# A change to a kernel

A Trainium2 kernel in raw Bass. Each change is traced through the code before it is run; then its result is given, and at the end why.

## The inputs

From the reference program:

~~~python
D_MODEL = 1024
BATCH = 1
SEQ = 512
DEPTH = 1
DEC_BATCH = 1
DEC_SEQ = 64
PAST_LEN = 256
CHUNK = 64
GLA_HEADS = 4
GLA_DK = 64
GLA_DV = 128
GLA_LOWRANK = 16
GLA_TAU = 16.0
GLA_BLOCK = 16
ATT_HEADS = 8
ATT_KV_HEADS = 2
ATT_HD = 64
IDX_HEADS = 4
IDX_DIM = 64
TOPK_MAX = 256
D_FF = 2816
EPS = 1e-6
GLA_QK = GLA_HEADS * GLA_DK
GLA_V = GLA_HEADS * GLA_DV
ATT_Q = ATT_HEADS * ATT_HD
ATT_KV = ATT_KV_HEADS * ATT_HD
MIX_WIDTH = GLA_V + ATT_Q
IN_WIDTH = 2 * GLA_QK + GLA_V + GLA_LOWRANK + GLA_V + ATT_Q + 2 * ATT_KV + IDX_HEADS * IDX_DIM + IDX_DIM + IDX_HEADS
kernel_name = 'hybrid_gla_dsa_macaron_stream_step'
_drawn_inputs = setup_inputs
def setup_inputs(seed: int = 0) -> dict:
    key = jax.random.key(seed)
    ks = iter(jax.random.split(key, 40))
    f32 = jnp.float32
    def nrm(shape, scale):
        return jax.random.normal(next(ks), shape, f32) * scale
    def gain(shape):
        return 1.0 + 0.02 * jax.random.normal(next(ks), shape, f32)
    D = D_MODEL
    return {
        'x_prompt': nrm((BATCH, SEQ, D), 1.0),
        'x_sample': nrm((DEC_BATCH, DEC_SEQ, D), 1.0),
        'c_prompt': nrm((BATCH, D), 1.0),
        'c_sample': nrm((DEC_BATCH, D), 1.0),
        'cache_k': nrm((DEPTH, DEC_BATCH, PAST_LEN, ATT_KV_HEADS, ATT_HD), 1.0),
        'cache_v': nrm((DEPTH, DEC_BATCH, PAST_LEN, ATT_KV_HEADS, ATT_HD), 1.0),
        'cache_idx_k': nrm((DEPTH, DEC_BATCH, PAST_LEN, IDX_DIM), 1.0),
        'state_gla': nrm((DEPTH, DEC_BATCH, GLA_HEADS, GLA_DK, GLA_DV), 0.5),
        'w_ada': nrm((DEPTH, D, 9 * D), 0.5 * D ** -0.5),
        'b_ada': nrm((DEPTH, 9 * D), 0.02),
        'g_ffn1': gain((DEPTH, D)),
        'w1_gate': nrm((DEPTH, D, D_FF), D ** -0.5),
        'w1_up': nrm((DEPTH, D, D_FF), D ** -0.5),
        'w1_down': nrm((DEPTH, D_FF, D), D_FF ** -0.5),
        'g_mix': gain((DEPTH, D)),
        'w_in': nrm((DEPTH, D, IN_WIDTH), D ** -0.5),
        'w_a2': nrm((DEPTH, GLA_LOWRANK, GLA_QK), GLA_LOWRANK ** -0.5),
        'b_a': nrm((DEPTH, GLA_QK), 0.1),
        'g_gla': gain((DEPTH, GLA_DV)),
        'g_q': gain((DEPTH, ATT_HD)),
        'g_k': gain((DEPTH, ATT_HD)),
        'w_out': nrm((DEPTH, MIX_WIDTH, D), MIX_WIDTH ** -0.5),
        'g_ffn2': gain((DEPTH, D)),
        'w2_gate': nrm((DEPTH, D, D_FF), D ** -0.5),
        'w2_up': nrm((DEPTH, D, D_FF), D ** -0.5),
        'w2_down': nrm((DEPTH, D_FF, D), D_FF ** -0.5),
        'g_out': gain((DEPTH, D)),
    }
def setup_inputs(seed=0):
    import zlib
    import numpy as np
    out = dict(_drawn_inputs(seed))
    spreads = {}
    factors = {'cache_k': 23.844,
     'state_gla': 3.783,
     'g_ffn1': 8.0,
     'g_gla': 179.603,
     'g_q': 200.0,
     'g_k': 25.048,
     'g_ffn2': 22.531,
     'g_out': 21.742,
     'cache_v': 8.0,
     'cache_idx_k': 6.005}
    for name, (base, spread) in spreads.items():
        noise = np.random.default_rng([zlib.crc32(name.encode()), seed]).standard_normal(out[name].shape)
        drawn = base * np.exp(spread * noise) if base else spread * noise
        out[name] = __import__('jax').numpy.asarray(drawn.astype(out[name].dtype))
    for name, factor in factors.items():
        out[name] = (out[name] * factor).astype(out[name].dtype)
    return out
~~~

## The kernel

This version passes the check below. Parts that the changes do not touch are left out, as marked.

~~~python
from contextlib import ExitStack
import numpy as np
import concourse.bass as bass
from concourse import mybir
ALU = mybir.AluOpType
ACT = mybir.ActivationFunctionType
F32 = mybir.dt.float32
F32R = mybir.dt.float32r
I32 = mybir.dt.int32
P = 128
D = 1024
KD = D // P
DFF = 2816
NF = DFF // P
NPROMPT = 512
NSAMPLE = 64
T = NPROMPT + NSAMPLE
HALF = T // 2
PAST = 256
LSAMPLE = PAST + NSAMPLE
CREDIT = 2
SPARE = 2
GLA_HEADS, GLA_DK, GLA_DV, LOWRANK, GBLOCK = 4, 64, 128, 16, 16
TAU = 16.0
HEADS, KV_HEADS, HD = 8, 2, 64
PER_KV = HEADS // KV_HEADS
IDX_HEADS = 4
EPS = 1e-6
TOPK_PROMPT = min(256, NPROMPT // 4)
TOPK_SAMPLE = min(256, LSAMPLE // 4)
INADMISSIBLE = -3.0e38
TAKEN = -3.4e38
DROPPED = -1.0e30
IQ, IK, GA, AK, AV, AQ, GQ, GK, GV, GR = 0, 2, 3, 4, 5, 6, 10, 12, 14, 18
NZ = 22
BESIDE = (9 * KD - 2 * KD) // 2
MIXER_LOADS = 16 * 7
DOWN_PARTS = ((0, 6), (6, 5), (11, 6), (17, 5))
TILES = [(P * i, P, P * (i + 1), TOPK_PROMPT // 8) for i in range(4)] + [(NPROMPT, NSAMPLE, LSAMPLE, TOPK_SAMPLE // 8)]
SAMPLE = 4
CONST_AT = {}
# ... lines 42 to 44 left out
NCONST = sum(w for _, w in CONST_AT.values())
def program(nc, I, O):
    with ExitStack() as ctx:
        at = [-(-nc.sbuf_base // 64) * 64]
        def place(name, shape, dt=F32, offset=None):
            size = 4 * int(np.prod(shape[1:]))
            if offset is None:
                offset = at[0]
                at[0] += -(-size // 32) * 32
            return nc.alloc_sbuf_tensor_at(name, list(shape), dt, offset=offset)
        x = place("x", [P, KD, T])
        mod = place("mod", [P, 9 * KD, 2])
# ... lines 57 to 62 left out
        sumsq = place("sumsq", [P, T])
        rstd = place("rstd", [P, T])
        tmp_a = place("tmp_a", [P, 2, T])
        tmp_b = place("tmp_b", [P, 2, T])
# ... lines 67 to 77 left out
        g_hi = place("g_hi", [P, NF, T], F32R)
        g_lo = place("g_lo", [P, NF, T], F32R)
# ... lines 80 to 108 left out
        after = at[0]
# ... lines 110 to 124 left out
        def c(name, rows=P):
            a, w = CONST_AT[name]
            return const[0:rows, a:a + w]
# ... lines 128 to 134 left out
        acc = ctx.enter_context(nc.psum_tensor("acc", [P, 4, 512], F32))
        aux = ctx.enter_context(nc.psum_tensor("aux", [P, 4, 512], F32))
        def sem(name):
            return ctx.enter_context(nc.semaphore(name))
        def accumulator(b):
            return acc[:, 2 * b:2 * b + 2, 0:HALF]
        def wide(b):
            return aux[:, 2 * b:2 * b + 2, 0:HALF]
        unused_products = aux[:, 2:4, :]
        def halves(ap):
            return ap.rearrange("p (a n) -> p a n", a=2)
        small_in, x_in, mixer_in = sem("small_in"), sem("x_in"), sem("mixer_in")
        units_in = [sem(f"units_in{n}") for n in range(KD // 2)]
        rows_in = [sem(f"rows_in{n}") for n in range(KD // 2)]
        cond_in, start_step = sem("cond_in"), sem("start_step")
        raw_in = [sem(f"raw_in{n}") for n in range(2)]
        ada_in = [sem(f"ada_in{n}") for n in range(2)]
        rounded, split, used = sem("rounded"), sem("split"), sem("used")
        cond_ready, cond_all_ready, start_sum, ada_step, ada_kept = (
            sem(n) for n in ("cond_ready", "cond_all_ready", "start_sum", "ada_step", "ada_kept"))
        mod_ready = sem("mod_ready")
        consts_ready, sq_ready, sumsq_ready, ss_ready, rms_ready, rstd_ready, scaled_even, scaled_odd, shifted, h_rounded, h_ready = (
            sem(n) for n in ("consts_ready", "sq_ready", "sumsq_ready", "ss_ready", "rms_ready", "rstd_ready",
                             "scaled_even", "scaled_odd", "shifted", "h_rounded", "h_ready"))
        silu_ready, g_full, g_rounded, g_ready, x_part, x_added, square_made = (
            sem(n) for n in ("silu_ready", "g_full", "g_rounded", "g_ready", "x_part", "x_added", "square_made"))
        z_ready, mix_rounded, mix_ready = sem("z_ready"), sem("mix_rounded"), sem("mix_ready")
        iw_made, iw_ready, logit_made, relu_ready, logit_used = (
            sem(n) for n in ("iw_made", "iw_ready", "logit_made", "relu_ready", "logit_used"))
        top_found, top_taken, tick = sem("top_found"), sem("top_taken"), sem("tick")
        za_made, log_ready, decay_ready, exp_ready, gla_in_ready = (
            sem(n) for n in ("za_made", "log_ready", "decay_ready", "exp_ready", "gla_in_ready"))
        qk_sq, qk_ss, qk_rms, qk_rstd, qk_wide, qk_ready = (
            sem(n) for n in ("qk_sq", "qk_ss", "qk_rms", "qk_rstd", "qk_wide", "qk_ready"))
# ... lines 169 to 182 left out
        SLOTS = len(TILES) * HEADS
        STEPS = T // GBLOCK
        def gla_steps(m):
            return [2 * m, 2 * m + 1] if m < 4 else [m + 4] if m + 4 < STEPS + 3 else []
        def state_slot(n):
            return (n + n // (NPROMPT // GBLOCK)) % 9
        def first_free(n):
            return n - 7 + n // (NPROMPT // GBLOCK)
        block = ctx.enter_context(nc.Block())
        @block.sync
        def _(sp):
            def load(u, slot, source, nk=KD):
                sp.wait_ge(split, u + 1)
                sp.dma_start(raw[:, slot, 0:nk, :], source.rearrange("p (k n) -> p k n", k=nk)).then_inc(raw_in[slot], 16)
            def load_pair(p):
                for j in range(2):
                    sp.wait_ge(ada_step, p * 4 + (2 * j - 2 + SPARE))
                    sp.dma_start(ada[:, j, :], I["w_ada_rows"][p * 2 + (KD + j)]).then_inc(ada_in[j], 16)
            def load_ffn(n, first, down_first):
                w_gate, w_up, w_down = I[f"w{n}_gate"], I[f"w{n}_up"], I[f"w{n}_down"]
                with sp.Fori(0, NF) as f:
# ... lines 204 to 207 left out
                with sp.Fori(0, KD // 2) as i:
# ... lines 209 to 211 left out
                    if n == 1:
                        load_pair(i + NF)
            sp.dma_start(cond[:, :, :], I["cond"]).then_inc(cond_in, 16)
            sp.dma_start(cond_all[:, :, :].rearrange("p s k -> p (s k)"), I["cond_row"].to_broadcast([P, 2 * D])).then_inc(cond_in, 16)
            sp.dma_start(mod[:, :, :], I["b_ada"]).then_inc(small_in, 16)
            sp.dma_start(gains[:, :, :], I["gains"]).then_inc(small_in, 16)
            for n in range(KD // 2):
# ... lines 219 to 223 left out
                if n == 1:
                    sp.dma_start(x[:, :, :], I["x"]).then_inc(x_in, 16)
            load_ffn(1, FFN1, DOWN1)
            with sp.Fori(0, 2) as i:
# ... lines 228 to 253 left out
            for k in range(KD):
                sp.wait_ge(y_ready, k + 1)
                sp.dma_start(O["yT"][:, k, :], tmp_a[:, k % 2, :] if k % 4 < 2 else tmp_b[:, k % 2, :]).then_inc(y_stored[k % 4], 16)
            for n in range(4):
                sp.wait_ge(y_stored[n], 16 * KD // 4)
            sp.wait_ge(stored, 16 * 5)
        @block.gpsimd
        def _(pool):
            pool.sem_inc(split, CREDIT)
            pool.memset(ones[:, :], 1.0).then_inc(consts_ready, 1)
            pool.memset(eps, EPS).then_inc(consts_ready, 1)
            def low_half(u, slot, nk=KD):
                pool.wait_ge(rounded, u + 1)
                pool.tensor_tensor(w_lo[:, slot, 0:nk, :], raw[:, slot, 0:nk, :], w_hi[:, slot, 0:nk, :].bitcast(F32),
                                   ALU.subtract).then_inc(split, 1)
            def ahead(first, down_first, next_size):
                with pool.Fori(0, NF // 2 - 1) as i:
                    for s in range(4):
# ... lines 272 to 279 left out
                for s in range(2 if next_size else 0):
                    low_half(down_first + 4 * KD + s, s, next_size)
            def paired(first, count):
                with pool.Fori(0, count // 2) as i:
                    for s in range(2):
                        low_half(i * 2 + (first + s), s)
            def scale_odd(n):
                pool.wait_ge(rstd_ready, n + 1)
                for k in range(1, KD, 2):
                    if k > 1:
                        pool.wait_ge(shifted, KD * n + k - 1)
                    pool.tensor_tensor(tmp_a[:, 1, :], x[:, k, :], rstd[:, :], ALU.mult).then_inc(scaled_odd, 1)
            for s in range(2):
                low_half(s, s)
            scale_odd(0)
            ahead(FFN1, DOWN1, KD)
            scale_odd(1)
            paired(Z0 + 2, NZ)
            pool.wait_ge(z_ready, NZ + SPARE)
            pool.wait_ge(split, WOUT + 2 + CREDIT)
            for r in range(2):
                if r:
                    pool.wait_ge(q_zero, 1)
                rows = slice(GLA_DK * (1 - r), GLA_DK * (2 - r))
                pool.memset(q_half[rows, :, r, :], 0.0).then_inc(q_zero, 1)
            pool.wait_ge(q_zero, 2)
            pool.wait_ge(mixer_in, MIXER_LOADS)
            for i, (t0, nt, _, _) in enumerate(TILES):
                for half in range(nt // (4 * GBLOCK)):
                    blocks = slice(4 * half, 4 * half + 4)
                    pool.wait_ge(tok_ready, i + 1)
                    if i:
                        pool.wait_ge(u_made, 8 * i - 4 + 4 * half)
                    pool.tensor_tensor(
                        k_block[0:nt, blocks, :],
# ... lines 315 to 321 left out
        def _(act):
            steps = [0]
            for s in (z_ready, silu_ready):
                act.sem_inc(s, SPARE)
            def settle(ins):
                steps[0] += 1
                ins.then_inc(act_step, 1)
                act.wait_ge(act_step, steps[0])
            def round_unit(n, u, slot, nk=KD):
                act.wait_ge(raw_in[slot], n)
                act.wait_ge(used, u + 1)
                act.activation(w_hi[:, slot, 0:nk, :], raw[:, slot, 0:nk, :], ACT.Copy).then_inc(rounded, 1)
            def round_next(u, slot, nk=KD):
                round_unit(16 * (u // 2 + 1), u, slot, nk)
            def norm(n, shift_at):
                act.wait_ge(ss_ready, n + 1)
                act.activation(halves(rstd[:, :]), aux[:, 0:2, 0:HALF], ACT.Sqrt, bias=eps, scale=1.0 / D).then_inc(rms_ready, 1)
                act.wait_ge(mod_ready, 1 + n)
                for k in range(KD):
                    act.wait_ge(scaled_odd if k % 2 else scaled_even, KD // 2 * n + k // 2 + 1)
                    if KD * n + k >= 2:
                        act.wait_ge(h_ready, KD * n + k - 1)
                    for s, cols in enumerate((slice(0, NPROMPT), slice(NPROMPT, T))):
                        ins = act.activation(tmp_b[:, k % 2, cols], tmp_a[:, k % 2, cols], ACT.Identity,
                                             bias=mod[:, shift_at + k, s:s + 1], scale=scale[:, k, s:s + 1])
                    ins.then_inc(shifted, 1)
                    if k % 2:
                        act.wait_ge(shifted, KD * n + k + 1)
                        act.activation(h_hi[:, k, :], tmp_b[:, 1, :], ACT.Copy).then_inc(h_rounded, 1)
            def ffn(n, first, down_first, next_size):
                done = NF * (n - 1)
                def silu(f):
                    act.wait_ge(used, f * 2 + (first + 1 + CREDIT))
                    act.wait_ge(g_full, f + (done + SPARE))
                    act.activation(halves(tmp_a[:, 0, :]), accumulator(0), ACT.Silu).then_inc(silu_ready, 1)
                act.preload_act_table(ACT.Silu)
                with act.Fori(0, NF // 2 - 1) as i:
                    for s in range(4):
                        round_unit(i * 32 + (8 * first + 16 * (s // 2) + 32), i * 4 + (first + 2 + s), s % 2)
                        if s % 2 == 0:
                            silu(i * 2 + s // 2)
                for s in range(4):
                    round_next(down_first - 2 + s, s % 2, KD if s < 2 else DOWN_PARTS[s % 2][1])
                    if s % 2 == 0:
                        silu(NF - 2 + s // 2)
                with act.Fori(0, KD // 2 - 1) as i:
                    for q in range(8):
                        round_unit(i * 64 + (8 * down_first + 16 * (q // 2) + 32), i * 8 + (down_first + 2 + q), q % 2,
                                   DOWN_PARTS[q % 2][1])
                for q in range(6):
                    round_next(down_first + 4 * KD - 6 + q, q % 2, DOWN_PARTS[q % 2][1])
                for s in range(2 if next_size else 0):
                    round_next(down_first + 4 * KD + s, s, next_size)
            act.wait_ge(cond_in, 32)
            act.activation(scond[:, :, :], cond[:, :, :], ACT.Silu).then_inc(cond_ready, 1)
            act.activation(cond_all[:, :, :], cond_all[:, :, :], ACT.Silu).then_inc(cond_all_ready, 1)
            act.wait_ge(consts_ready, 2)
            for k in range(KD):
                act.wait_ge(x_in, 16)
                if k >= 2:
                    act.wait_ge(sumsq_ready, k - 1)
                act.activation(tmp_b[:, k % 2, :], x[:, k, :], ACT.Square).then_inc(sq_ready, 1)
            for s in range(2):
                round_next(s, s)
            norm(0, 0)
            ffn(1, FFN1, DOWN1, KD)
            norm(1, 3 * KD)
            def z_pair(i):
                for j in range(2):
                    round_unit(i * 16 + (8 * Z0 + 32), i * 2 + (Z0 + 2 + j), j)
                    act.wait_ge(used, i * 2 + (Z0 + j + 1 + CREDIT))
                    act.activation(halves(z[:, bass.ds(i * 2 + j, 1), :].rearrange("p o n -> p (o n)")), accumulator(j),
                                   ACT.Copy).then_inc(z_ready, 1)
            with act.Fori(0, 2) as i:
                z_pair(i)
            act.wait_ge(iw_made, 1)
# ... lines 398 to 401 left out
            for m in range(4 * IDX_HEADS):
                _, nq, nk, _ = TILES[1 + m // IDX_HEADS]
                act.wait_ge(logit_made, m + 1)
                if m >= 2:
                    act.wait_ge(logit_used, m - 1)
                act.activation(tmp_a[0:nq, m % 2, 0:nk], aux[0:nq, 1 + m % 3, 0:nk], ACT.Relu).then_inc(relu_ready, 1)
            z_pair(2)
            for j in range(2):
# ... lines 410 to 428 left out
            act.wait_ge(v_turned, 1)
            act.activation(v_prompt[:, :, :], aux[:, 0, :].rearrange("p (i n) -> p i n", i=4), ACT.Copy).then_inc(v_ready, 1)
            act.activation(v_sample[0:NSAMPLE, 2, :], aux[0:NSAMPLE, 1, 0:P], ACT.Copy).then_inc(v_ready, 1)
            z_pair(5)
            act.wait_ge(qk_ss, 5)
# ... lines 434 to 439 left out
            def turned_tile(i):
                _, nt, _, _ = TILES[i]
                act.wait_ge(tok_made, i + 1)
                if i >= 2:
                    act.wait_ge(inter_made, 8 * (i - 1))
                if i:
                    act.wait_ge(block_ready, 2 * i)
                act.activation(v_tok[0:nt, i % 2, :], acc[0:nt, 0, :], ACT.Copy)
                act.activation(k_tok[0:nt, :], acc[0:nt, 1, 0:2 * P], ACT.Copy).then_inc(tok_ready, 1)
            def gla_out(i):
                t0, nt, _, _ = TILES[i]
                act.wait_ge(inter_made, min(8 * (i + 1), STEPS))
                for j in range(2):
                    ins = act.activation(z[:, GV + 2 * j:GV + 2 * j + 2, t0:t0 + nt],
                                         acc[:, 2 + j, 0:2 * P].rearrange("p (h n) -> p h n", h=2)[:, :, 0:nt], ACT.Copy)
                ins.then_inc(o_ready, 1)
            def gla_step(n):
                i, b = n // 8, n % 8
                if b == 2 and 1 <= i <= SAMPLE:
                    gla_out(i - 1)
                if b == 4 and i < SAMPLE:
                    turned_tile(i + 1)
                if n == STEPS + 2:
                    gla_out(SAMPLE)
            def turned(m):
                ti, r = m // HEADS, m % PER_KV
                _, nq, nk, _ = TILES[ti]
                act.wait_ge(pT_made, m + 1)
                if m >= PER_KV:
                    act.wait_ge(pv_made, m // PER_KV)
                full, rest = nk // P, nk % P
                src = aux[:, 1, :].rearrange("p (n q) -> p n q", n=4)
                if rest:
                    act.activation(probs_t[0:rest, full, r, 0:nq], src[0:rest, full, 0:nq], ACT.Copy)
                act.activation(probs_t[:, 0:full, r, 0:nq], src[:, 0:full, 0:nq], ACT.Copy).then_inc(pT_ready, 1)
            def gathered(g):
                ti, kv = g // KV_HEADS, g % KV_HEADS
                t0, nq, _, _ = TILES[ti]
                rows = slice(HD * kv, HD * kv + HD)
                act.wait_ge(pv_made, g + 1)
                act.activation(z[rows, AQ:AQ + 4, t0:t0 + nq],
                               aux[rows, 2, :].rearrange("p (r q) -> p r q", r=4)[:, :, 0:nq], ACT.Copy).then_inc(att_ready, 1)
            turned_tile(0)
            for r in range(2):
# ... lines 484 to 512 left out
            act.wait_ge(ss_ready, 4)
            act.activation(halves(rstd[:, :]), aux[:, 0:2, 0:HALF], ACT.Sqrt, bias=eps, scale=1.0 / D).then_inc(rms_ready, 1)
        @block.tensor
        def _(pe):
            pe.sem_inc(used, CREDIT)
            def product(u, slot, b, operand_hi, operand_lo, ks, first=True, last=True, arrives=None):
                pe.wait_ge(split, u + (1 + CREDIT))
                for n, k in enumerate(ks):
                    if arrives:
                        pe.wait_ge(arrives[0], arrives[1] + k + 1)
                    for m, (w, a) in enumerate(((w_hi, operand_hi), (w_hi, operand_lo), (w_lo, operand_hi))):
                        for half in range(2):
                            ins = pe.matmul(acc[:, 2 * b + half, 0:HALF], w[:, slot, n, :],
                                            a[:, k, HALF * half:HALF * (half + 1)],
                                            start=first and n == 0 and m == 0, stop=last and n == len(ks) - 1 and m == 2)
                ins.then_inc(used, 1)
            def mean_square(n):
                pe.wait_ge(sumsq_ready, [8, 16, 24, 32][n])
                for half in range(2):
                    ins = pe.matmul(aux[:, half, 0:HALF], ones[:, :], sumsq[:, HALF * half:HALF * (half + 1)],
                                    start=True, stop=True)
                ins.then_inc(ss_ready, 1)
            def ffn(n, first, down_first):
                done = NF * (n - 1)
                def hidden(f, arrives=None):
                    pe.wait_ge(silu_ready, f + (done + SPARE))
                    product(f * 2 + first, 0, 0, h_hi, h_lo, range(KD), arrives=arrives)
                    pe.wait_ge(g_full, f + (done + SPARE))
                    product(f * 2 + (first + 1), 1, 1, h_hi, h_lo, range(KD))
                hidden(0, (h_ready, 2 * KD * (n - 1)))
                hidden(1)
                with pe.Fori(1, NF // 2) as i:
                    for s in range(2):
                        hidden(i * 2 + s)
                pe.wait_ge(g_ready, NF * n + SPARE)
                with pe.Fori(0, KD // 2) as i:
                    for j in range(2):
                        pe.wait_ge(x_added, i * 2 + (2 * KD * (n - 1) + j - 1 + SPARE))
                        for q, (k0, nk) in enumerate(DOWN_PARTS):
                            product(i * 8 + (down_first + 4 * j + q), q % 2, j, g_hi, g_lo, range(k0, k0 + nk),
                                    q == 0, q == 3)
                mean_square(2 * n - 1)
            pe.wait_ge(cond_ready, 1)
            pe.wait_ge(consts_ready, 2)
            for u in range(KD):
                pe.wait_ge(units_in[u // 2], 16)
                for k in range(KD):
                    ins = pe.matmul(aux[:, 2, 2 * u:2 * u + 2], ada_units[:, u, k, :], scond[:, k, :],
                                    start=(k == 0), stop=(k == KD - 1))
            ins.then_inc(start_sum, 1)
            mean_square(0)
            ffn(1, FFN1, DOWN1)
            def z_pair(i, arrives=None):
                for j in range(2):
                    pe.wait_ge(z_ready, i * 2 + (j - 1 + SPARE))
                    product(i * 2 + (Z0 + j), j, j, h_hi, h_lo, range(KD), arrives=arrives if j == 0 else None)
            for i in range(2):
                z_pair(i, (h_ready, KD) if i == 0 else None)
            pe.wait_ge(z_ready, 4 + SPARE)
            pe.wait_ge(mixer_in, MIXER_LOADS)
# ... lines 573 to 597 left out
            for i in range(4):
                pe.transpose(aux[:, 0, P * i:P * i + P], z[:, AV, P * i:P * i + P], ident)
            pe.transpose(aux[0:NSAMPLE, 1, 0:P], z[:, AV, NPROMPT:T], ident).then_inc(v_turned, 1)
            z_pair(5)
            for j in range(5):
# ... lines 603 to 622 left out
            def turn_tile(i):
                t0, nt, _, _ = TILES[i]
                if i:
                    pe.wait_ge(attn_ready, i)
                for h in range(GLA_HEADS):
                    pe.transpose(acc[0:nt, 0, P * h:P * h + P], z[:, GV + h, t0:t0 + nt], ident)
                for j in range(2):
                    ins = pe.transpose(acc[0:nt, 1, P * j:P * j + P], z[:, GK + j, t0:t0 + nt], ident)
                ins.then_inc(tok_made, 1)
            def tile_scores(i):
                t0, nt, _, _ = TILES[i]
                pe.wait_ge(tok_ready, i + 1)
                for h in range(GLA_HEADS):
                    rows = slice(GLA_DK * (h % 2), GLA_DK * (h % 2) + GLA_DK)
                    ins = pe.matmul(acc[0:nt, h % 2, P * (h // 2):P * (h // 2) + nt], k_dec[rows, h // 2, t0:t0 + nt],
                                    z[rows, GQ + h // 2, t0:t0 + nt], start=True, stop=True)
                ins.then_inc(attn_made, 1)
            def addition(n):
                i, b = n // 8, n % 8
                _, nt, _, _ = TILES[i]
                pe.wait_ge(block_ready, 2 * i + b // 4 + 1)
                if n:
                    pe.wait_ge(s_ready, n)
                for h in range(GLA_HEADS):
                    rows = slice(GLA_DK * (h % 2), GLA_DK * (h % 2) + GLA_DK)
                    ins = pe.matmul(aux[rows, 3, P * (h // 2):P * (h // 2) + P], k_block[0:nt, b, GLA_DK * h:GLA_DK * (h + 1)],
                                    v_tok[0:nt, i % 2, P * h:P * h + P], start=True, stop=True)
                ins.then_inc(u_made, 1)
            def within(i):
                _, nt, _, _ = TILES[i]
                pe.wait_ge(attn_ready, i + 1)
                if i:
                    pe.wait_ge(o_ready, i)
                for h in range(GLA_HEADS):
                    at_h = P * (h % 2)
                    ins = pe.matmul(acc[:, 2 + h // 2, at_h:at_h + nt], v_tok[0:nt, i % 2, P * h:P * h + P],
                                    attn[0:nt, i % 2, h, 0:nt], start=(h % 2 == 0), stop=False, skip_group_check=True)
                if nt < P:
                    ins.then_inc(o_within, 1)
                    pe.wait_ge(o_within, 1)
# ... lines 663 to 676 left out
            def gla_addition(n):
                if n < STEPS:
                    addition(n)
            def gla_step(n):
                i, b = n // 8, n % 8
                if b == 2 and n < STEPS:
                    within(i)
                if 2 <= n < STEPS + 2:
                    from_state(n - 2)
                if b == 3 and i < SAMPLE:
                    turn_tile(i + 1)
                if b == 6 and i < SAMPLE:
                    tile_scores(i + 1)
            def gla_mean_square():
                for h in range(GLA_HEADS):
                    pe.wait_ge(gla_sq, h + 1)
                    for half in range(2):
                        ins = pe.matmul(acc[0:4, half, 0:HALF], gla_sum[:, h, :],
                                        q_half[:, h // 2, h % 2, HALF * half:HALF * (half + 1)], start=(h == 0), stop=(h == 3))
                ins.then_inc(gla_ss, 1)
            def gla_spread_out(h):
                pe.wait_ge(gla_rstd, 1)
                if h >= 2:
                    pe.wait_ge(gla_in_ready, 2 + 2 * (h - 2) + 1)
                for half in range(2):
                    ins = pe.matmul(acc[:, 2 * (h % 2) + half, 0:HALF], gla_spread[0:4, h, :],
                                    rstd[0:4, HALF * half:HALF * (half + 1)], start=True, stop=True)
                ins.then_inc(gla_wide, 1)
            def turn(m):
                _, nq, nk, _ = TILES[m // HEADS]
                pe.wait_ge(p_ready, m + 1)
                if m:
                    pe.wait_ge(pT_ready, m)
                for n in range(-(-nk // P)):
                    w = min(P, nk - P * n)
                    ins = pe.transpose(aux[0:w, 1, P * n:P * n + nq], tmp_a[0:nq, m % 2, P * n:P * n + w],
                                       ident[0:nq, 0:nq])
                ins.then_inc(pT_made, 1)
# ... lines 715 to 736 left out
            def head_scores(m):
                ti, kv, r = m // HEADS, m % HEADS // PER_KV, m % PER_KV
                t0, nq, nk, _ = TILES[ti]
                rows = slice(HD * kv, HD * kv + HD)
                if m:
                    pe.wait_ge(s_biased, m)
                keys = kT_sample[rows, :] if ti == SAMPLE else z[rows, AK, 0:nk]
                pe.matmul(aux[0:nq, 0, 0:nk], z[rows, AQ + r, t0:t0 + nq], keys, start=True, stop=True).then_inc(s_made, 1)
            head_scores(0)
            for m in range(SLOTS + 1):
# ... lines 747 to 774 left out
        def _(vec):
            steps = [0]
            for s in (x_added, g_full, g_ready, ada_step, ada_kept, top_taken):
                vec.sem_inc(s, SPARE)
            def mark(ins):
                steps[0] += 1
                ins.then_inc(vec_step, 1)
                return steps[0]
            def settle(ins):
                vec.wait_ge(vec_step, mark(ins))
            def modulate(n, scale_at, gate_at):
                wide = gains[:, n, :].rearrange("p (k o) -> p k o", o=1).to_broadcast([P, KD, 2])
                settle(vec.tensor_scalar(scale[:, :, :], mod[:, scale_at:scale_at + KD, :], 1.0, None, ALU.add))
                vec.tensor_tensor(scale[:, :, :], scale[:, :, :], wide, ALU.mult).then_inc(mod_ready, 1)
            def out_gate(gate_at, factor):
                settle(vec.tensor_scalar(gate[:, :, :], mod[:, gate_at:gate_at + KD, :], factor, None, ALU.mult))
            def norm(n):
                vec.wait_ge(rms_ready, n + 1)
                vec.reciprocal(rstd[:, :], rstd[:, :]).then_inc(rstd_ready, 1)
                vec.wait_ge(rstd_ready, n + 1)
                def scale_even(k):
                    vec.tensor_tensor(tmp_a[:, 0, :], x[:, k, :], rstd[:, :], ALU.mult).then_inc(scaled_even, 1)
                scale_even(0)
                for k in range(KD):
                    if k % 2 == 0:
                        vec.wait_ge(shifted, KD * n + k + 1)
                        rounded_h = mark(vec.tensor_copy(h_hi[:, k, :], tmp_b[:, 0, :]))
                        if k + 2 < KD:
                            scale_even(k + 2)
                        vec.wait_ge(vec_step, rounded_h)
                    else:
                        vec.wait_ge(h_rounded, KD // 2 * n + k // 2 + 1)
                    vec.tensor_tensor(h_lo[:, k, :], tmp_b[:, k % 2, :], h_hi[:, k, :].bitcast(F32),
                                      ALU.subtract).then_inc(h_ready, 1)
            def pair(p):
                vec.wait_ge(ada_kept, p + SPARE)
                for j in range(2):
                    vec.wait_ge(ada_in[j], p * 16 + 16)
                    for s in range(2):
                        vec.wait_ge(ada_step, p * 4 + (2 * j + s + SPARE))
                        vec.tensor_tensor_reduce(unused_products, halves(ada[:, j, :]), halves(cond_all[:, s, :]), 1.0, 0.0,
                                                 ALU.mult, ALU.add, ada_part[:, 2 * j + s:2 * j + s + 1]).then_inc(ada_step, 1)
                vec.wait_ge(ada_step, p * 4 + (4 + SPARE))
                units = mod[:, bass.ds(p * 2 + 2 * KD, 2), :].rearrange("p u s -> p (u s)")
                vec.tensor_tensor(units, units, ada_part, ALU.add).then_inc(ada_kept, 1)
            def add_out(d, b, count, made):
                vec.wait_ge(used, made)
                a = accumulator(b)
                for lo, hi, s, last in ((0, HALF, 0, 0), (HALF, NPROMPT, 0, 0), (NPROMPT, T, 1, 1)):
                    part = a[:, lo // HALF, lo % HALF:lo % HALF + hi - lo]
                    xs = x[:, bass.ds(d, 1), lo:hi].rearrange("p o n -> p (o n)")
                    gs = gate[:, bass.ds(d, 1), s:s + 1].rearrange("p o n -> p (o n)")
                    ins = vec.scalar_tensor_tensor(xs, part, gs, xs, ALU.mult, ALU.add)
                    if last:
                        ins.then_inc(x_added, 1)
                    else:
                        ins.then_inc(x_part, 1)
                vec.wait_ge(x_added, count + (1 + SPARE))
                vec.wait_ge(x_part, count * 2 + 2)
                xs = x[:, bass.ds(d, 1), :].rearrange("p o n -> p (o n)")
                vec.tensor_tensor(tmp_b[:, b, :], xs, xs, ALU.mult).then_inc(square_made, 1)
                vec.wait_ge(square_made, count + 1)
                vec.wait_ge(sumsq_ready, count + KD)
                vec.tensor_tensor(sumsq[:, :], sumsq[:, :], tmp_b[:, b, :], ALU.add).then_inc(sumsq_ready, 1)
            def zero_sumsq():
                settle(vec.memset(sumsq[:, :], 0.0))
            def ffn(n, added):
                down_first = DOWN1 if n == 1 else DOWN2
                done = NF * (n - 1)
                def hidden(f):
                    if n == 1:
                        pair(f)
                    vec.wait_ge(silu_ready, f + (done + 1) + SPARE)
                    vec.wait_ge(used, f * 2 + ((FFN1 if n == 1 else FFN2) + 2 + CREDIT))
                    vec.wait_ge(g_ready, f + done + SPARE)
                    vec.tensor_tensor(halves(tmp_a[:, 1, :]), halves(tmp_a[:, 0, :]), accumulator(1), ALU.mult).then_inc(g_full, 1)
                    vec.wait_ge(g_full, f + (done + 1) + SPARE)
                    hi = g_hi[:, bass.ds(f, 1), :].rearrange("p o n -> p (o n)")
                    lo = g_lo[:, bass.ds(f, 1), :].rearrange("p o n -> p (o n)")
                    vec.tensor_copy(hi, tmp_a[:, 1, :]).then_inc(g_rounded, 1)
                    vec.wait_ge(g_rounded, f + (done + 1))
                    vec.tensor_tensor(lo, tmp_a[:, 1, :], hi.bitcast(F32), ALU.subtract).then_inc(g_ready, 1)
                with vec.Fori(0, NF // 2) as i:
                    for s in range(2):
                        hidden(i * 2 + s)
                if n == 1:
                    vec.wait_ge(ada_kept, NF + SPARE)
                out_gate(2 * KD if n == 1 else 8 * KD, 0.5)
                zero_sumsq()
                with vec.Fori(0, KD // 2) as i:
                    if n == 1:
                        pair(i + NF)
                    for j in range(2):
                        add_out(i * 2 + j, j, i * 2 + (added + j), i * 8 + (down_first + 4 * j + 4 + CREDIT))
            def start_unit(u):
                vec.wait_ge(rows_in[u // 2], 16)
                for s in range(2):
                    if u:
                        vec.wait_ge(start_step, 2 * u + s - 1)
                    vec.tensor_tensor_reduce(acc[:, 2 * s:2 * s + 2, :], halves(ada_rows[:, u, :]), halves(cond_all[:, s, :]),
                                             1.0, 0.0, ALU.mult, ALU.add, start_part[:, u, s:s + 1]).then_inc(start_step, 1)
            vec.wait_ge(cond_all_ready, 1)
            settle(vec.memset(sumsq[:, :], 0.0))
            for u in range(4):
                start_unit(u)
            vec.wait_ge(x_in, 16)
            for k in range(KD):
                vec.wait_ge(sq_ready, k + 1)
                if k:
                    vec.wait_ge(sumsq_ready, k)
                vec.tensor_tensor(sumsq[:, :], sumsq[:, :], tmp_b[:, k % 2, :], ALU.add).then_inc(sumsq_ready, 1)
            for u in range(4, KD):
                start_unit(u)
            vec.wait_ge(start_sum, 1)
            vec.wait_ge(start_step, 2 * KD)
            vec.wait_ge(small_in, 32)
            mark(vec.tensor_tensor(mod[:, KD:2 * KD, :], mod[:, KD:2 * KD, :], start_part[:, :, :], ALU.add))
            settle(vec.tensor_tensor(mod[:, 0:KD, :], mod[:, 0:KD, :],
                                     aux[:, 2, 0:2 * KD].rearrange("p (u s) -> p u s", s=2), ALU.add))
            modulate(0, KD, None)
            norm(0)
            ffn(1, 0)
            vec.wait_ge(ada_kept, NF + KD // 2 + SPARE)
            modulate(1, 4 * KD, None)
            norm(1)
            with vec.Fori(0, 2) as i:
                pair(i + (NF + KD // 2))
            vec.wait_ge(mixer_in, MIXER_LOADS)
            vec.wait_ge(z_ready, 4 + SPARE)
            mark(vec.tensor_copy(ikT_sample[:, PAST:LSAMPLE], z[:, IK, NPROMPT:T]))
            vec.wait_ge(vec_step, steps[0])
            vec.wait_ge(iw_ready, 1)
            for m in range(4 * IDX_HEADS):
                n, h = m // IDX_HEADS, m % IDX_HEADS
# ... lines 909 to 925 left out
            def top_rounds(start, stop, tiles, before):
                each = len(tiles)
                with vec.Fori(start, stop) as i:
                    for q, n in enumerate(tiles):
                        _, nq, nk, _ = TILES[1 + n]
                        vec.wait_ge(top_taken, i * each + (before - start * each + q) + SPARE)
                        vec.sem_inc(tick, 1)
                        vec.max(top[0:nq, q, :], score[0:nq, n, 0:nk]).then_inc(top_found, 1)
                        vec.wait_ge(top_found, i * each + (before - start * each + q + 1))
                        vec.sem_inc(tick, 1)
                        vec.match_replace(score[0:nq, n, 0:nk], top[0:nq, q, :], score[0:nq, n, 0:nk], TAKEN).then_inc(top_taken, 1)
# ... lines 937 to 955 left out
            for j, n in enumerate(tiles):
                if j == 4:
                    vec.wait_ge(qk_ss, 1)
                vec.tensor_tensor((tmp_a if j % 4 < 2 else tmp_b)[:, j % 2, :], z[:, n, :], z[:, n, :], ALU.mult).then_inc(qk_sq, 1)
            top_rounds(6, rounds_s, together, 4 * 6)
            vec.wait_ge(qk_rms, 1)
# ... lines 962 to 989 left out
            def tile_mask(i):
                _, nt, _, _ = TILES[i]
                vec.wait_ge(attn_made, i + 1)
                if i >= 2:
                    vec.wait_ge(inter_made, 8 * (i - 1))
                mask = c("causal", nt)[:, 0:nt].bitcast(I32).rearrange("p (o n) -> p o n", o=1).to_broadcast([nt, 2, nt])
                for r in range(2):
                    ins = vec.copy_predicated(attn[0:nt, i % 2, r:4:2, 0:nt], mask,
                                              acc[0:nt, r, 0:2 * P].rearrange("p (h n) -> p h n", h=2)[:, :, 0:nt])
                ins.then_inc(attn_ready, 1)
# ... lines 1000 to 1014 left out
            def gla_step(n):
                if n < STEPS:
                    new_state(n)
                if n % 8 == 7 and n // 8 < SAMPLE:
                    tile_mask(n // 8 + 1)
            def gla_squares():
                vec.wait_ge(o_ready, len(TILES))
                for h in range(GLA_HEADS):
                    vec.tensor_tensor(q_half[:, h // 2, h % 2, :], z[:, GV + h, :], z[:, GV + h, :], ALU.mult).then_inc(gla_sq, 1)
            def gla_finish(h):
                vec.wait_ge(gla_wide, h + 1)
                vec.wait_ge(gla_silu, 1)
                vec.scalar_tensor_tensor(halves(z[:, GV + h, :]), halves(z[:, GV + h, :]), gain_gla,
                                         accumulator(h % 2), ALU.mult, ALU.mult).then_inc(gla_in_ready, 1)
                vec.wait_ge(gla_in_ready, 2 + 2 * h + 1)
                vec.tensor_tensor(z[:, GV + h, :], z[:, GV + h, :], z[:, GR + h, :], ALU.mult).then_inc(gla_in_ready, 1)
            def scaled_probs(m):
                _, nq, _, _ = TILES[m // HEADS]
                nk = TILES[m // HEADS][2]
                vec.wait_ge(p_exp, m + 1)
                settle(vec.reciprocal(stats[0:nq, m % 2, 3:4], stats[0:nq, m % 2, 2:3]))
                vec.tensor_scalar(tmp_a[0:nq, m % 2, 0:nk], tmp_a[0:nq, m % 2, 0:nk], stats[0:nq, m % 2, 3:4], None,
                                  ALU.mult).then_inc(p_ready, 1)
# ... lines 1038 to 1040 left out
            def slanted_bias(m):
                ti = m // HEADS
                _, nq, nk, _ = TILES[ti]
                first_dist = 384 - (P * ti if ti != SAMPLE else PAST)
                dist = c("dist", nq)[:, first_dist:first_dist + nk]
                dropped = bias0[0:nq, 0:nk] if ti == 0 else score[0:nq, ti - 1, 0:nk]
                return mark(vec.scalar_tensor_tensor(tmp_b[0:nq, m % 2, 0:nk], dist, -(2.0 ** -(m % HEADS + 1)), dropped,
                                                     ALU.mult, ALU.add))
# ... lines 1049 to 1076 left out
            for k in range(KD):
                source = z[:, GV + k, :] if k < 4 else z[:, AQ + k - 4, :]
                vec.wait_ge(mix_rounded, k + 1)
                vec.tensor_tensor(h_lo[:, k, :], source, h_hi[:, k, :].bitcast(F32), ALU.subtract).then_inc(mix_ready, 1)
            out_gate(5 * KD, 1.0)
            zero_sumsq()
            with vec.Fori(0, KD // 2) as i:
                for j in range(2):
                    add_out(i * 2 + j, j, i * 2 + (KD + j), i * 2 + (WOUT + j + 1 + CREDIT))
            modulate(2, 7 * KD, None)
            norm(2)
            vec.wait_ge(stored, 16 * 5)
            ffn(2, 2 * KD)
            vec.wait_ge(rms_ready, 4)
            settle(vec.reciprocal(rstd[:, :], rstd[:, :]))
            for k in range(KD):
                if k >= 4:
                    vec.wait_ge(y_stored[k % 4], 16 * (k // 4))
                y = (tmp_a if k % 4 < 2 else tmp_b)[:, k % 2, :]
                vec.scalar_tensor_tensor(y, x[:, k, :], gains[:, 3, k:k + 1], rstd[:, :], ALU.mult, ALU.mult).then_inc(y_ready, 1)
def constants():
    p = np.arange(P)
    out = np.zeros((P, NCONST), np.float32)
    def put(name, value, rows=P):
        a, w = CONST_AT[name]
        out[0:rows, a:a + w] = np.asarray(value, np.float32).reshape(rows, w)
# ... lines 1103 to 1105 left out
    put("carry", np.tile(np.arange(T) % GBLOCK != 0, (P, 1)))
# ... lines 1107 to 1117 left out
INPUTS = {
# ... lines 1119 to 1124 left out
OUTPUTS = {"yT": (P, KD, T), "kT": (P, T), "vT": (P, T), "ikT": (HD, T), "state_prompt": (P, 2, GLA_DV),
           "state_sample": (P, 2, GLA_DV)}
def laid_out(v):
    v = {n: np.asarray(a) for n, a in v.items()}
    def units(w):
        k, n = w.shape
        return w.reshape(k // P, P, n // P, P).transpose(2, 1, 0, 3).reshape(n // P, P, k)
    def by_partition(a):
        return a.reshape(-1, P).T
# ... lines 1134 to 1142 left out
    out["small"] = np.stack([np.tile(v["g_q"][0], 2), np.tile(v["g_k"][0], 2), v["g_gla"][0],
# ... lines 1144 to 1164 left out
def kernel(**inputs):
# ... lines 1166 to 1168 left out
    given = {n: nc.dram_tensor(f"{n}_in", shape, F32, kind="ExternalInput").ap() for n, shape in INPUTS.items()}
    made = {n: nc.dram_tensor(f"{n}_out", shape, F32, kind="ExternalOutput").ap() for n, shape in OUTPUTS.items()}
# ... lines 1171 to 1181 left out
~~~

## The check

Each version is built for the chip and then run in the instruction-level simulator with its race detector on. The run must end, and the outputs must be finite and agree with the reference within bounds. A version can fail by a data race, a semaphore race, a deadlock, NaN or inf, wrong values, a read of memory that it has not written, or a refusal by the build. The simulator fills memory that was never written with NaN and refuses most reads of bytes that still belong to an earlier tile.

## Change 1, to the kernel above

~~~diff
--- before.py
+++ after.py
@@ -146,7 +146,7 @@
         small_in, x_in, mixer_in = sem("small_in"), sem("x_in"), sem("mixer_in")
         units_in = [sem(f"units_in{n}") for n in range(KD // 2)]
         rows_in = [sem(f"rows_in{n}") for n in range(KD // 2)]
-        cond_in, start_step = sem("cond_in"), sem("start_step")
+        cond_in, start_step, sumsq_zero = sem("cond_in"), sem("start_step"), sem("sumsq_zero")
         raw_in = [sem(f"raw_in{n}") for n in range(2)]
         ada_in = [sem(f"ada_in{n}") for n in range(2)]
         rounded, split, used = sem("rounded"), sem("split"), sem("used")
@@ -289,6 +289,14 @@
                     if k > 1:
                         pool.wait_ge(shifted, KD * n + k - 1)
                     pool.tensor_tensor(tmp_a[:, 1, :], x[:, k, :], rstd[:, :], ALU.mult).then_inc(scaled_odd, 1)
+            pool.memset(sumsq[:, :], 0.0).then_inc(sumsq_zero, 1)
+            pool.wait_ge(sumsq_zero, 1)
+            for k in range(KD):
+                pool.wait_ge(sq_ready, k + 1)
+                if k:
+                    pool.wait_ge(sumsq_ready, k)
+                pool.tensor_tensor(sumsq[:, :], sumsq[:, :], tmp_b[:, k % 2, :], ALU.add).then_inc(sumsq_ready, 1)
+            pool.wait_ge(sumsq_ready, KD)
             for s in range(2):
                 low_half(s, s)
             scale_odd(0)
@@ -544,8 +552,12 @@
                 with pe.Fori(1, NF // 2) as i:
                     for s in range(2):
                         hidden(i * 2 + s)
-                pe.wait_ge(g_ready, NF * n + SPARE)
-                with pe.Fori(0, KD // 2) as i:
+                for j in range(2):
+                    for q, (k0, nk) in enumerate(DOWN_PARTS):
+                        if j == 0:
+                            pe.wait_ge(g_ready, NF * (n - 1) + k0 + nk + SPARE)
+                        product(down_first + 4 * j + q, q % 2, j, g_hi, g_lo, range(k0, k0 + nk), q == 0, q == 3)
+                with pe.Fori(1, KD // 2) as i:
                     for j in range(2):
                         pe.wait_ge(x_added, i * 2 + (2 * KD * (n - 1) + j - 1 + SPARE))
                         for q, (k0, nk) in enumerate(DOWN_PARTS):
@@ -559,8 +571,10 @@
                 for k in range(KD):
                     ins = pe.matmul(aux[:, 2, 2 * u:2 * u + 2], ada_units[:, u, k, :], scond[:, k, :],
                                     start=(k == 0), stop=(k == KD - 1))
-            ins.then_inc(start_sum, 1)
-            mean_square(0)
+                if u == KD - 1:
+                    ins.then_inc(start_sum, 1)
+                if u == KD - 2:
+                    mean_square(0)
             ffn(1, FFN1, DOWN1)
             def z_pair(i, arrives=None):
                 for j in range(2):
@@ -874,16 +888,7 @@
                     vec.tensor_tensor_reduce(acc[:, 2 * s:2 * s + 2, :], halves(ada_rows[:, u, :]), halves(cond_all[:, s, :]),
                                              1.0, 0.0, ALU.mult, ALU.add, start_part[:, u, s:s + 1]).then_inc(start_step, 1)
             vec.wait_ge(cond_all_ready, 1)
-            settle(vec.memset(sumsq[:, :], 0.0))
-            for u in range(4):
-                start_unit(u)
-            vec.wait_ge(x_in, 16)
-            for k in range(KD):
-                vec.wait_ge(sq_ready, k + 1)
-                if k:
-                    vec.wait_ge(sumsq_ready, k)
-                vec.tensor_tensor(sumsq[:, :], sumsq[:, :], tmp_b[:, k % 2, :], ALU.add).then_inc(sumsq_ready, 1)
-            for u in range(4, KD):
+            for u in range(KD):
                 start_unit(u)
             vec.wait_ge(start_sum, 1)
             vec.wait_ge(start_step, 2 * KD)
~~~

### Trace

1. Hunks in order.
- Semaphores: adds `sumsq_zero`.
- GpSimd: adds a memset of `sumsq` and eight adds of `tmp_b[:, k % 2, :]` into it, with waits on `sumsq_zero`, `sq_ready`, `sumsq_ready`.
- PE `ffn`: the first two down outputs (i=0, j=0,1) are unrolled. The whole-block wait `g_ready >= NF*n + SPARE` becomes four partial ones, and two `x_added` waits go. This touches `acc` banks 0-3, `g_hi`, `g_lo`.
- PE start: `mean_square(0)` moves to after u=6, and `start_sum` is on the last matmul of u=7. This touches `aux` banks 0, 1, 2.
- VectorE start: removes the `sumsq` memset, the `x_in` wait and the eight adds; `start_unit` runs 0 to 7.

2. GpSimd adds. All operands (`sumsq`, `tmp_b`) are fp32 in SBUF, which is legal there. The memset is followed by `pool.wait_ge(sumsq_zero, 1)`. For k=0 the add waits `sq_ready >= 1`. For k=3 it waits `sq_ready >= 4` and `sumsq_ready >= 3`, so add 2 has completed. For k=7 it waits 8 and 7. ScalarE reuses a `tmp_b` slot at k=2 only after `sumsq_ready >= 1`, the add that read slot 0. Closed by `act.wait_ge(sumsq_ready, k - 1)`.

3. Can this stall? ScalarE's squares need `consts_ready >= 2`, which GpSimd raises before its new block, and `x_in`, which no printed GpSimd step feeds. ScalarE rounds units 0 and 1 only after the squares, so GpSimd's `low_half(0, 0)` coming later costs nothing. No cycle shows.

4. Removed VectorE waits. Does anything order `x` before `scale_even(0)`? ScalarE waits `x_in`, then `sq_ready` to GpSimd, `sumsq_ready` to PE, `ss_ready` to ScalarE, `rms_ready` to VectorE's `norm(0)`. That holds. The later `zero_sumsq` by VectorE follows the same chain, so it is after PE's read of `sumsq`. `vec_step` values come from the `steps[0]` counter, so dropping one `settle` shifts both sides alike. The `sumsq_ready` increments 9 and up by VectorE come after all eight of GpSimd's, by that chain too.

5. PE start. `mean_square(0)` has its own local `ins`, writes `aux` banks 0 and 1, and waits for 8. The u=7 matmuls then write bank 2 columns 14 and 15, while ScalarE may read banks 0 and 1: different banks. VectorE reads bank 2 after `start_sum`, which is on the last of those matmuls. Each u is a closed group, so nothing in bank 2 is left partial by the interleaving. Sound.

6. Down projection, `g` operands. q=0 reads k 0..5 after `g_ready >= 22(n-1)+8`; with SPARE 2 that means f=0..5 have their `lo` written, and `hi` before it. q=1 waits 13 more than the base, q=2 19, q=3 24. The operands are ordered.

7. Down projection, accumulators. The old wait for all 22 `g_ready` also showed that every reader of `acc` was done: `silu(21)` on ScalarE reads `accumulator(0)`, and VectorE's `hidden(21)` reads `accumulator(1)`. Does the new q=0 have any substitute for the first? With j=0 and q=0, `product(down_first, 0, 0, ...)` writes `acc` banks 0 and 1, `start=True`.

8. Run the tail for n=1, with `down_first = first + 44`. Gate(21) is unit first+42, up(21) unit first+43. PE's waits after gate(21):
- Up(21): `g_full >= 21 + SPARE`, that is, f=20 finished; and `split` for its unit.
- Down q=0: `g_ready >= 8`, which concerns f=0..5 only; and `split >= down_first + 1 + CREDIT`.
None of these names `silu_ready` for f=21. The last `silu_ready` wait is in `hidden(21)`, value 21+SPARE, which covers f=20.

9. Could `split` carry the order indirectly? GpSimd's `low_half(down_first, 0)` waits `rounded >= down_first + 1`. ScalarE's tail runs `round_next(down_first - 2 + s, ...)` and, for even s, then `silu(NF - 2 + s // 2)`. At s=2 it rounds unit down_first first and only then runs `silu(21)`. So `rounded` reaches down_first+1 before `silu(21)` begins; `split` follows from GpSimd with no knowledge of it. Unit down_first+1 is rounded after `silu(21)`, but it guards q=1, one product too late.

10. Could `used` hold it? Rounding unit down_first waits `used >= down_first + 1`, meaning products up to gate(21) completed; that is also `silu(21)`'s own wait. It starts both and orders neither after the other. So `silu(21)`'s read of `acc` banks 0 and 1 and PE's down q=0 write are concurrent. The Trainium skill's PSUM page says that two engines on one bank and quadrant collide without arbitration, and that the hardware does not stall. In time, GpSimd's subtract over 1024 columns and the up(21) product probably outlast the Silu, but that is a duration, not an order. Part of `ahead` is left out; `low_half` itself is printed and waits only on `rounded`. A further unseen GpSimd wait there is the one thing that could alter this.

11. Remaining places. For j=1, `accumulator(1)` is written after PE has waited, at j=0 q=3, for all 22 `g_ready`, which follow the VectorE read. The dropped `x_added` waits are 1 and 2 for n=1, met by SPARE; for n=2 they are 17 and 18, met by the earlier 16 additions, which precede `norm(2)` and its `h_ready`. The loop from i=1 keeps its waits with unchanged indices.

12. Weighing. The startup move is ordered throughout. The down unrolling loses the one wait that put the last Silu read of `accumulator(0)` before the next write of it. Values would likely come out right under usual timing, and the run would end, so the fault to expect is the race detector naming ScalarE's read of `acc` banks 0-1 against PE's matmul in `ffn(1, ...)`. Forecast: a data race.

Verdict before the run: it fails with a data race (chance of passing: 7 in 100).

### Result

The version failed with a data race.

~~~text
PsumBankConflict: PSUM bank conflict (core 0): PE WRITE(acc) and the earlier Activation READ(acc) both use PSUM bank 0, partitions 0-31, and nothing orders them: the earlier instruction is Activation instruction #98 and engine PE is only synchronized with Activation instructions through #97.
Prior Instruction I-955 : ACT Activation wait:S[g_full]>=23 out=[dt.float32@tmp_a_58_set:[[1152, 128], [1, 576]]] in=[dt.float32@acc_set:[[2048, 128], [512, 2], [1, 288]], 0, 1, 0] func=ActivationFunctionType.Silu  update:S[silu_ready]++1
Current Instruction I-2299 :  PE Matmult wait:S[split]>=47 out=[dt.float32@acc_set:[[2048, 128], [1, 288]]] in=[dt.float32r@g_hi_67_set:[[12672, 128], [1, 288]], dt.float32r@w_hi_62_set:[[2048, 128], [1, 128]]] start_tensor_calc=True stop_tensor_calc=False tile_size=(128, 128) tile_position=(0, 0) 
~~~

## Trying a fix

Steps 7 to 10 found it. The Activation's `g_full` >= 23 is 21 + SPARE, so `silu(21)`; the PE's `split` >= 47 is unit 44, down q=0. PE reaches Activation #97, not #98. A `silu_ready` wait covering f=21 is missing.

~~~diff
--- before.py
+++ after.py
@@ -553,4 +553,5 @@
                     for s in range(2):
                         hidden(i * 2 + s)
+                pe.wait_ge(silu_ready, NF * n + SPARE)
                 for j in range(2):
                     for q, (k0, nk) in enumerate(DOWN_PARTS):
~~~

For n=1 the wait is 24: SPARE plus 22 Silus; for n=2 it is 46. The last Silu thus precedes the first down matmul in both calls. `silu(21)` needs only gate(21) and `g_full` of f=20, never a down product, so no cycle arises. `accumulator(1)` is covered by q=3's full `g_ready` wait. The remaining risk is a second fault, perhaps in the start move, that this message hid. Chance of passing: 91 in 100.

The patched version passed the check.

The run confirms the added order in the simulator; the patched version was not run on a chip. The patch cures the fault and keeps the partial `g_ready` waits, giving up only the overlap of down q=0 with the last Silu. "needs only gate(21) and `g_full` of f=20" is too narrow: `silu(21)` also stands behind ScalarE's rounding of unit 44, which waits on `raw_in`. The loads that raise it are partly left out; that the patched run ended shows that this wait needs no down product either.

## Why change 1 failed

The deciding rule, from the message and the PSUM page: two engines on one bank and quadrant must be ordered. The old whole-block `g_ready` wait supplied that order, since its last increment follows VectorE's wait for the last Silu. The Trainium skill says the hardware raises `PSUM_COLLISION` and corrupts data, so a chip is exposed; whether the accesses would overlap in time there was not run.

The trace in hindsight. The forecast was right, and the cause is the one reported. Steps 7 to 9 decided it.

A detail in step 10 is probably false: "GpSimd's subtract over 1024 columns". Unit down_first is rounded with `DOWN_PARTS[0][1]`, 6 parts, so 6 × 128 = 768 columns; the matching GpSimd call is left out, so 768 is likely there. The duration guess built on it carried no weight.

Step 10 also left open an unseen wait in `ahead`; the message settles that nothing there orders the pair. Step 3's `x_in` remark rested on partly left-out loads. The patched version keeps the startup move of steps 2 to 5 unchanged and passed, though no run tested that move alone.

To carry over. When one wait for a whole phase is split into partial waits, list every engine's reads and writes that the old wait covered, including accesses to the PSUM banks about to be written, not just the operands of the next matmul, and find what still orders each one.
